# A change to a kernel

A Trainium2 kernel in raw Bass. Each change is traced through the code before it is run; then its result is given, and at the end why.

## The inputs

From the reference program:

~~~python
D_MODEL = 1024
BATCH = 1
SEQ = 256
DEPTH = 2
HEAD_DIM = 64
A_WIDTH = D_MODEL // 2
A_HEADS = A_WIDTH // HEAD_DIM
DILATED_BRANCHES = ((128, 1), (512, 4), (2048, 16))
BLOCK = 128
B_WIDTH = D_MODEL // 2
B_GROUPS = 4
B_GROUP_CH = B_WIDTH // B_GROUPS
CHUNK = 128
C_WIDTH = D_MODEL // 2
CONV_WIDTH = 31
D_WIDTH = D_MODEL // 2
D_HEADS = D_WIDTH // HEAD_DIM
N_BUCKETS = 32
MAX_DISTANCE = 2048
N_GROUPS = 4
EXPERTS_PER_GROUP = 4
N_EXPERTS = N_GROUPS * EXPERTS_PER_GROUP
EXPERT_TOP_K = 2
D_EXPERT = D_MODEL // 2
EPS = 1e-6
NEG = -1e30
N_EVEN = (DEPTH + 1) // 2
N_ODD = DEPTH // 2
DEPTH_2 = 1
GRID_W = 64
D_A = D_MODEL
A_BLOCKS = 16
A_BW = D_A // A_BLOCKS
CONV_W = 4
RG_C = 8.0
N_HEADS = 16
D_B = N_HEADS * HEAD_DIM
WIN_R = 8
WIN_C = 16
IN_SPLITS = (D_A, D_A, D_B, D_B, D_B, D_B, D_MODEL, D_MODEL)
IN_COLS = sum(IN_SPLITS)
_drawn_inputs = setup_inputs
def setup_inputs(seed=0):
    out = dict(first_inputs(seed))
    for name, value in second_inputs(seed + 1).items():
        if name != "x":
            out[name + "_2"] = value
    return out
def setup_inputs(seed=0):
    import zlib
    import numpy as np
    out = dict(_drawn_inputs(seed))
    spreads = {}
    factors = {'ev_gmlp_ln_g': 3.842,
     'ev_gmlp_ln_b': 8.0,
     'ev_b_s': 2.827,
     'od_b_dw': 7.937,
     'od_conv_ln_g': 2.678,
     'od_conv_ln_b': 8.0,
     'moe_b_group': 8.0,
     'moe_b_router': 8.0,
     'g_pre_2': 3.391,
     'b_r_f_2': 50.764,
     'b_i_f_2': 29.635,
     'b_r_b_2': 59.419,
     'b_i_b_2': 29.833,
     'rpb_2': 8.0,
     'g_final_2': 8.53,
     'conv_b_2': 4.234}
    for name, (base, spread) in spreads.items():
        noise = np.random.default_rng([zlib.crc32(name.encode()), seed]).standard_normal(out[name].shape)
        drawn = base * np.exp(spread * noise) if base else spread * noise
        out[name] = __import__('jax').numpy.asarray(drawn.astype(out[name].dtype))
    for name, factor in factors.items():
        out[name] = (out[name] * factor).astype(out[name].dtype)
    return out
~~~

## The kernel

This version passes the check below. Parts that the changes do not touch are left out, as marked.

~~~python
from contextlib import ExitStack
import numpy as np
import concourse.bass as bass
from concourse import mybir
F32 = mybir.dt.float32
BF16 = mybir.dt.bfloat16
I32 = mybir.dt.int32
ALU = mybir.AluOpType
ACT = mybir.ActivationFunctionType
AX = mybir.AxisListType.X
P = 128
D = 1024
KT = D // P
S = 256
TT = S // P
HW = 512
# ... lines 17 to 21 left out
PAIRS = EXPERTS // 2
# ... lines 23 to 25 left out
CONV = 31
PAD = CONV - 1
ADA_SEG = 12
TWO_A, TWO_B = 5, 4
N_ADA = 2 * ADA_SEG + 6
GRID = 64
WIN = 16
# ... lines 33 to 36 left out
K_ID, K_GE, K_LT, K_ONE, K_NEG, K_NAM, K_IOTA, K_W = 0, 128, 256, 384, 512, 640, 704, 832
K_END = 836
K2_MULT, K2_LE, K2_END = 0, 256, 384
def tables():
# ... lines 41 to 43 left out
    a[:, K_GE:K_GE + P] = i[:, None] >= i[None, :]
    a[:, K_LT:K_LT + P] = i[:, None] < i[None, :]
    a[:, K_ONE:K_ONE + P] = 1.0
    a[:, K_NEG:K_NEG + P] = np.where(i[:, None] < i[None, :], 0.0, NEG)
    col = i % GRID
    first = np.clip(col - WIN // 2, 0, GRID - WIN)
    kc = np.arange(GRID)
    inside = (kc[None] >= first[:, None]) & (kc[None] < first[:, None] + WIN)
# ... lines 52 to 69 left out
def stream():
    u = [("ada", n) for n in range(4)]
    u += [("ev", 0), ("ada", 4), ("ev", 1), ("ada", 5), ("ev", 2)]
    u += [("ev", 4), ("ada", 6), ("ev", 3), ("ada", 7)]
# ... lines 74 to 81 stand in the diff
    u += [("pa", 0), ("pa", 1), ("in", 15), ("pb", 0), ("pb", 1), ("wo", 0), ("wo", 1)]
    return u
def program(nc, a, out):
    ctx = ExitStack()
    with ctx:
        named = {}
        def sem(name):
            if name not in named:
                named[name] = ctx.enter_context(nc.semaphore(name))
            return named[name]
# ... lines 92 to 97 left out
        cv = sb("cv", [P, CV_END])
        mod = sb("mod", [P, N_ADA * 4])
        kc = sb("kc", [P, K_END])
        gate_bc = sb("gate_bc", [P, D])
        ada_part = sb("ada_part", [P, HW])
        c_rep = sb("c_rep", [P, 2, KT, 32])
        gs = sb("gs", [P, 5, 2, KT])
        small = sb("small", [P, 64])
# ... lines 106 to 115 left out
        ps = [ctx.enter_context(nc.psum_tensor(f"bank{n}", [P, 512], F32)) for n in range(8)]
        def at(kb, *shape):
            n = int(np.prod(shape))
            v = arena[:, int(kb * 256):int(kb * 256) + n]
            if len(shape) == 2:
                v = v.rearrange("p (a b) -> p a b", b=shape[1])
            if len(shape) == 3:
                v = v.rearrange("p (a b c) -> p a b c", b=shape[1], c=shape[2])
            return v
        xn = at(0, TT, D)
        hT = at(8, KT, S)
        oT = at(16, KT, S)
        qT, kT, v_tok = at(24, 4, S), at(28, 4, S), at(32, TT, HW)
        gv, uT = at(36, TT, HW), at(40, 4, S)
        lng_bc, lnb_bc, bs_bc = at(44, HW), at(46, HW), at(48, 4, P)
        wsT, ws_raw = at(50, 4, P), at(52, 4, P)
        onehot, rel_ext, bias_rows = at(54, 384), at(55.5, 8), at(56, 384)
        stage = at(57.5, 4, P)
        bias_a = at(76, 8, S)
        k2 = at(84, K2_END)
        pr = at(60.5, 2, 512)
        prT = at(64.5, 512)
# ... lines 138 to 144 stand in the diff
        x_cur, g_cur, silu_g = at(56, KT, P), at(60, S), at(61, HW)
        hid, hidT, y_pair = at(64, HW), at(66, 4, P), at(68, D)
        o_w = [at(24, 4096), at(40, 4096), at(56, 4096)]
        o_hidT, o_silu = at(16, 4, S), at(20, 4, S)
        fn_bc = at(72, D)
        zbT = at(0, KT, S)
        xa_raw = at(36, KT, 3 + S)
        gaT = at(36, KT, S)
        xc = at(44.5, KT, S)
        gbT = at(44.5, KT, S)
        yaT = at(52.5, KT, S)
        rg_t, rg_ti, rg_root = ([at(66.5 + 2 * n + w, S) for w in range(2)] for n in range(3))
        rg_u, rg_hf, rg_hb, rg_inv, rg_dec = (at(kb, S) for kb in (72.5, 73.5, 74.5, 82, 83))
        bias_n = at(76, 2, 2, 6 * GRID)
        rg_w = at(84, 2, 4, P)
        gf_bc = at(24, D)
        ident = kc[:, K_ID:K_ID + P]
        ge = kc[:, K_GE:K_GE + P]
        lt = kc[:, K_LT:K_LT + P]
        ones = kc[:, K_ONE:K_ONE + P]
        neg_diag = kc[:, K_NEG:K_NEG + P]
        bias_dram = nc.dram_tensor("bias_rows_dram", (8, P, 384), F32, kind="Internal").ap()
        rpb_dram = nc.dram_tensor("rpb_rows_dram", (16, GRID, 7, P), F32, kind="Internal").ap()
        rpb_pad = at(32, 7, P)
        def bc(ap, shape):
            return ap.to_broadcast(shape)
# ... lines 171 to 175 left out
        for name in ("ev0 ev1 ev2 ev4 ev3 mixA gateA evo0 evo1 gateB "
                     "od0 od1 od2 od3 od4 gateC odo0 odo1 gateD "
# ... lines 178 to 180 left out
        unit_of = {f"{kind}{i}": n for n, (kind, i) in enumerate(units) if kind != "moe"}
        def full_at(eng, name, b):
# ... lines 183 to 186 left out
            elif b:
# ... lines 188 to 191 left out
            return ps[k], bank_free[k]
        def taken(eng, name):
            n = dense[name]
            for b in range(2):
# ... lines 196 to 201 stand in the diff
                self.eng, self.sem, self.n = eng, sem(name), 0
            def __call__(self, ins):
                ins.then_inc(self.sem, 1)
                self.n += 1
            def wait(self):
                self.eng.wait_ge(self.sem, self.n)
        SUMSQ, RSTD, NEGMAX, DEN, RDEN, BN, MV = 0, 2, 4, 8, 12, 16, 30
        w_of = {
            "ev": a["ev_w_in"][0], "evo": a["ev_w_out"][0], "od": a["od_w_in"][0], "odo": a["od_w_out"][0],
# ... lines 211 to 222 left out
        for j in range(4):
            rows.append((2 * P + CONV * j, a["od_w_dw"][0, :, j * P:(j + 1) * P], CONV))
# ... lines 225 to 230 left out
        def _(sp):
# ... lines 232 to 242 left out
            while n < len(units):
                kind, i = units[n]
                if kind == "moe":
                    w_gate, w_up, w_down = (a[f"moe_w_{w}"][i] for w in ("gate", "up", "down"))
                    first = moe_start[i]
                    with sp.Fori(0, PAIRS) as j:
                        for m, (w, e) in enumerate([(w_gate, 0), (w_gate, 1), (w_up, 0), (w_up, 1),
                                                    (w_down, 0), (w_down, 1)]):
                            s = (first + m) % RING
                            sp.wait_ge(unit_done, j * RING + (first + m - RING + 1))
# ... lines 253 to 267 left out
        def _(pe):
# ... lines 269 to 280 left out
            def by_channel(name, rhs):
                w = weights()
                for b in range(2):
                    k0 = bank_of(name, b)
                    for t in range(2):
                        c = (2 * b + t) * P
                        for k in range(KT):
                            mm = pe.matmul(ps[k0][:, t * S:(t + 1) * S], w[:, k, c:c + P], rhs[:, k, :],
                                           start=(k == 0), stop=(k == KT - 1))
                    mm.then_inc(unit_done if b else bank_full[k0], 1)
# ... lines 291 to 295 left out
                        mm = pe.matmul(ps[k0][:, :], lhs[:, k, b * P:(b + 1) * P], w[:, k, :],
                                       start=(k == 0), stop=(k == KT - 1))
                    mm.then_inc(unit_done if b else bank_full[k0], 1)
            ada = [0, 0]
# ... lines 300 to 322 stand in the diff
                pe.wait_ge(sem("diag_ready"), "ABCDE".index(name[-1]) + 1)
                for b in range(2):
                    k0 = bank_of(name, b)
                    pe.matmul(ps[k0][:, :], ones, gate_bc[:, b * 512:(b + 1) * 512], start=True, stop=True)\
                      .then_inc(bank_full[k0], 1)
            def turn_x(r):
                pe.wait_ge(sem("xn_ready_act"), r + 1)
                pe.wait_ge(sem("xn_ready_dve"), r + 1)
                for b in range(4):
                    for k in (2 * b, 2 * b + 1):
                        for t in range(TT):
                            o = (k % 2) * S + t * P
                            mm = pe.transpose(ps[b][:, o:o + P], xn[:, t, k * P:(k + 1) * P], ident)
# ... lines 336 to 340 left out
            for n, (lo, rows) in enumerate(((0, P), (P, 116), (CV_DW, 124), (CV_CW2, 32))):
                mm = pe.transpose(ps[5][:, n * P:n * P + rows], stage[0:rows, n, :], ident[0:rows, 0:rows])
# ... lines 343 to 349 left out
            for g in range(4):
                mm = pe.transpose(ps[6][:, g * P:(g + 1) * P], ws_raw[:, g, :], ident)
            mm.then_inc(sem("ws_full"), 1)
            for n in range(4):
                ada_main()
                ada_columns()
            turn_x(0)
            head = [0]
# ... lines 358 to 366 stand in the diff
                    pe.matmul(bank[:, 0:S], q[:, P:S], k[:, :], start=True, stop=True)
# ... lines 368 to 374 stand in the diff
                mm.then_inc(sem("scores_full"), 1)
            def turn(n, kind):
# ... lines 377 to 385 stand in the diff
                    if kind == "dilated":
                        blocks = [p[:, S:S + P], p[:, 0:P], p[:, P:S]]
                    else:
                        blocks = [p[:, 0:P], p[:, S:S + P], p[:, P:S], p[:, S + P:2 * S]]
                    for m, blk in enumerate(blocks):
                        mm = pe.transpose(ps[5][:, m * P:(m + 1) * P], blk, ident)
# ... lines 392 to 398 stand in the diff
                    pe.matmul(o, vt[:, 0, :], rhs[:, 0:S], start=True, stop=False)
                    mm = pe.matmul(o, vt[:, 1, :], rhs[:, S:2 * S], start=False, stop=True)
                else:
                    pe.matmul(o, vt[:, 0, :], rhs[:, 0:S], start=True, stop=True)
                    mm = pe.matmul(o[:, P:S], vt[:, 1, :], rhs[:, S:S + P], start=False, stop=True,
                                   skip_group_check=True)
# ... lines 405 to 414 stand in the diff
                    values(base + h - lo, h, kind)
                    after(h)
            def experts(layer):
                first = moe_start[layer]
                taken(pe, "gateB" if layer == 0 else "gateD")
                pe.wait_ge(sem("rw_loaded"), 16 * 7 * (layer + 1))
                for t in range(TT):
                    for k in range(KT):
                        mm = pe.matmul(ps[4][:, 20 * t:20 * t + 20], hT[:, k, t * P:(t + 1) * P], rw[:, k, :],
# ... lines 424 to 428 left out
                pe.matmul(ps[5][:, 16:32], ones, mask[:, 0, :], start=True, stop=False)
                pe.matmul(ps[5][:, 16:32], lt, mask[:, 1, :], start=False, stop=True)
                pe.matmul(ps[5][:, 32:48], ones, mask[:, 0, :], start=True, stop=False)
                pe.matmul(ps[5][:, 32:48], ones, mask[:, 1, :], start=False, stop=True)\
                  .then_inc(sem("rank_full"), 1)
                pe.wait_ge(sem("over_ready"), layer + 1)
                pe.matmul(ps[4][:, 0:32], ones, rt[:, 576:608], start=True, stop=True)\
# ... lines 436 to 438 left out
                for b in range(4):
                    mm = pe.matmul(ps[b][:, :], zero[:, 0:P], zero, start=True, stop=True, skip_group_check=True)
                def landed(m, j):
                    n = first + m
# ... lines 443 to 479 left out
                def scatter(j):
                    for t in range(TT):
                        for half in range(2):
                            mm = pe.matmul(ps[2 * t + half][:, :], g_cur[:, t * P:(t + 1) * P],
                                           y_pair[:, half * 512:(half + 1) * 512], start=False, stop=True,
                                           skip_group_check=True)
# ... lines 486 to 575 left out
            ada_columns()
            for name in ("ev0", "ev1", "ev2"):
                taken(pe, name)
            def between_a(h):
                if h == 0:
                    by_token("ev4", hT)
                elif h == 1:
                    by_channel("ev3", hT)
                elif h > TWO_A:
                    ada_columns()
# ... lines 586 to 597 left out
                if h == 5:
                    gate_rows("gateA")
            def after_a(h):
                ada_columns()
                if h >= TWO_A:
                    ada_main()
            heads(0, 8, "dilated", between_a, after_a, lambda h: ada_main())
            ada_columns()
            pe.wait_ge(sem("o_taken"), 8)
            pe.wait_ge(sem("o_b_ready"), 1)
            by_token("evo0", oT)
            by_token("evo1", oT)
            turn_x(1)
            gate_rows("gateB")
# ... lines 612 to 647 stand in the diff
            ada_main()
            ada_columns()
            by_token("odo1", oT)
            turn_x(3)
            gate_rows("gateD")
# ... lines 653 to 655 left out
            by_channel("in0", hT)
            by_channel("in1", hT)
            by_channel("in4", hT)
            by_channel("in6", hT)
            by_token("in8", hT)
# ... lines 661 to 672 left out
            def between_c(h):
                recurrence_gates(h, 0)
                if h in between_near:
                    by_channel(between_near[h], hT)
            heads(0, 8, "near", between_c, lambda h: recurrence_gates(h, 1))
            by_channel("in5", hT)
            by_channel("in7", hT)
            by_token("in9", hT)
# ... lines 681 to 697 left out
        def _(act):
            step = Steps(act, "act_steps")
            act.dma_start(x[:, :, :], a["x"].rearrange("b (t p) d -> p (b t) d", p=P)).then_inc(sem("x_loaded"), 16)
            act.dma_start(kc[:, :], a["k_main"]).then_inc(sem("kc_loaded"), 16)
# ... lines 702 to 708 left out
            act.copy(cv[:, CV_DW:CV_DW + 124], ps[5][:, 2 * P:2 * P + 124])
            act.copy(cv[:, CV_CW2:CV_END], ps[5][:, 3 * P:3 * P + 32]).then_inc(sem("cv_ready"), 1)
            act.wait_ge(sem("cv_ready"), 1)
            for n, c0 in enumerate((CV_C, CV_C2)):
                ins = act.activation(c_rep[:, n, :, :], bc(cv[:, c0:c0 + KT].unsqueeze(2), [P, KT, 32]), ACT.Silu)
            ins.then_inc(sem("c_ready"), 1)
            step(act.activation(rgt[:, 0:16], cv[:, CV_LF:CV_LF + 16], ACT.Abs))
            step.wait()
            act.activation(rgt[:, 0:16], rgt[:, 0:16], ACT.Exp, scale=-1.0).then_inc(sem("lam_exp_ready"), 1)
            act.wait_ge(sem("bias_full"), 1)
            act.copy(bias_rows[0:8, :], ps[5][0:8, 0:384]).then_inc(sem("bias_rows_ready"), 1)
            def square(s):
                for t in range(TT):
                    ins = act.activation(xn[:, t, :], x[:, t, :], ACT.Square,
                                         accum_out=small[:, SUMSQ + t:SUMSQ + t + 1])
                ins.then_inc(sem("sumsq_ready"), 1)
            def root(v, ready, done, n=1):
                act.wait_ge(sem(ready), n)
                act.activation(v, v, ACT.Sqrt).then_inc(sem(done), 1)
            def norm_root(s):
                root(small[:, RSTD:RSTD + 2], "ms_ready", "root_ready", s + 1)
            def normalise(s, r):
                norm_root(s)
                act.wait_ge(sem("rstd_ready"), s + 1)
                act.activation(xn[:, 1, :], x[:, 1, :], ACT.Copy, scale=small[:, RSTD + 1:RSTD + 2])\
                   .then_inc(sem("xn_ready_act"), 1)
            def turned(r):
                act.wait_ge(sem("gain_ready"), r + 1)
                sh = (0, 24, 48, 72, 96)[r]
                for b in (0, 2):
                    act.wait_ge(sem("turned"), 4 * r + b + 1)
                    for k in (2 * b, 2 * b + 1):
                        ins = act.activation(hT[:, k, :], ps[b][:, (k % 2) * S:(k % 2 + 1) * S], ACT.Identity,
                                             bias=mod[:, sh + k:sh + k + 1], scale=gs[:, r, 0, k:k + 1])
                ins.then_inc(sem("hT_act"), 1)
            parts = [0]
# ... lines 745 to 752 stand in the diff
                act.activation(dst, v, func, scale=scale).then_inc(free, 1)
            def both(name, dst, func=ACT.Copy, scale=1.0):
                take(name, 0, dst[:, 0:2, :], func, scale)
                take(name, 1, dst[:, 2:4, :], func, scale)
# ... lines 757 to 760 left out
            def softmax_exp(kind):
# ... lines 762 to 765 left out
                width = (S, P) if kind == "dilated" else (S, S)
                for m in range(2):
                    c = NEGMAX + 2 * (n % 2) + m
                    kw = {} if kind == "dilated" else {
                        "accum_out": small[:, DEN + 2 * (n % 2) + m:DEN + 2 * (n % 2) + m + 1]}
                    ins = act.activation(p[:, m * S:m * S + width[m]], p[:, m * S:m * S + width[m]], ACT.Exp,
                                         bias=small[:, c:c + 1], **kw)
                ins.then_inc(sem("exp_ready"), 1)
            def softmaxes(n):
                return n if n < 8 else n - 8
            def softplus_parts():
# ... lines 777 to 799 stand in the diff
            def experts(layer):
                done = PAIRS * layer
                first = moe_start[layer]
                act.wait_ge(sem("route_max_ready"), 2 * layer + 1)
                act.activation(rt[:, 40:48], rt[:, 40:48], ACT.Exp).then_inc(sem("route_exp_ready"), 1)
                act.wait_ge(sem("route_max_ready"), 2 * layer + 2)
                act.activation(rt[:, 48:50], rt[:, 48:50], ACT.Exp).then_inc(sem("route_exp_ready"), 1)
                def tokens_taken(j):
                    sh = (24, 72)[layer]
                    act.wait_ge(sem("gather_full"), 2 * j + (2 * done + 1))
                    for k in range(4):
                        ins = act.activation(x_cur[:, k, :], ps[6][:, k * P:(k + 1) * P], ACT.Identity,
                                             bias=mod[:, sh + k:sh + k + 1],
                                             scale=gs[:, 2 * layer + 1, 0, k:k + 1])
                    ins.then_inc(sem("x_cur_act"), 1)
                def pair(j, last=False):
                    act.wait_ge(unit_done, j * 6 + (first + 2))
# ... lines 817 to 820 left out
                    act.copy(hidT[:, :, :], ps[4][:, :].rearrange("p (a b) -> p a b", b=P)).then_inc(sem("hidT_ready"), 1)
# ... lines 822 to 824 left out
                    act.copy(g_cur, ps[5][:, 0:S]).then_inc(sem("g_cur_ready"), 1)
                    act.wait_ge(sem("down_full"), j + (done + 1))
                    act.copy(y_pair[:, 0:512], ps[6][:, :]).then_inc(sem("y_pair_act"), 1)
# ... lines 828 to 850 left out
            for n in range(4):
                ada_part_copy()
            turned(0)
            take("ev0", 0, qT[:, 0:2, :], scale=0.125)
            ada_part_copy()
            take("ev1", 0, kT[:, 0:2, :])
            ada_part_copy()
            take("ev2", 0, v_tok[:, 0, :])
            softmax_exp("dilated")
            for h in range(8):
# ... lines 861 to 864 left out
                elif h == 1:
                    both("ev3", uT, ACT.Gelu_apprx_tanh)
                if h == 1:
                    root(small[:, MV + 4:MV + 6], "gv_var_ready", "gv_root_ready")
                if h == 5:
                    gate_rows("gateA")
                turned_probs(h, 384)
                ada_part_copy()
                head_out(h, h, 0)
                if h >= TWO_A:
                    ada_part_copy()
# ... lines 876 to 879 left out
            gate_rows("gateB")
            experts(0)
            overflow(0)
            act.wait_ge(sem("x_ready"), 2)
            square(2)
            normalise(2, 2)
# ... lines 886 to 911 stand in the diff
                                     bias=cv[:, CV_LNB + ct:CV_LNB + ct + 1], scale=cv[:, CV_LNG + ct:CV_LNG + ct + 1])
            ins.then_inc(sem("o_c_ready"), 1)
            ada_part_copy()
# ... lines 915 to 918 left out
            gate_rows("gateD")
# ... lines 920 to 935 left out
            tokens("in8", v_tok)
            def half_tanh(name, dst, signal=None):
                for b in range(2):
                    if signal is None:
                        take(name, b, dst[:, 2 * b:2 * b + 2, :], ACT.Tanh, 0.5)
                        continue
                    src, _ = full_at(act, name, b)
                    act.activation(dst[:, 2 * b:2 * b + 2, :], src[:, :].rearrange("p (a b) -> p a b", b=S),
                                   ACT.Tanh, scale=0.5).then_inc(sem(signal), 1)
            def recurrence(ct, way):
# ... lines 946 to 950 left out
                hr, hi = 16 + 16 * way + ct, 24 + 16 * way + ct
# ... lines 952 to 1002 left out
        def _(dve):
            step = Steps(dve, "dve_steps")
            def stt(out_, in0, scalar, in1, op0, op1):
                return dve.scalar_tensor_tensor(out_, in0, scalar, in1, op0, op1)
            def ttr(out_, in0, in1, op0, op1, start, acc):
                return dve.tensor_tensor_reduce(out_, in0, in1, 1.0, start, op0, op1, acc)
            def rstd(s):
                dve.wait_ge(sem("sumsq_ready"), s + 1)
                dve.tensor_scalar(small[:, RSTD:RSTD + 2], small[:, SUMSQ:SUMSQ + 2], 1.0 / D, EPS,
                                  ALU.mult, ALU.add).then_inc(sem("ms_ready"), 1)
                dve.wait_ge(sem("root_ready"), s + 1)
                dve.reciprocal(small[:, RSTD:RSTD + 2], small[:, RSTD:RSTD + 2]).then_inc(sem("rstd_ready"), 1)
                dve.wait_ge(sem("rstd_ready"), s + 1)
            def normalise(s):
                rstd(s)
                dve.tensor_scalar(xn[:, 0, :], x[:, 0, :], small[:, RSTD:RSTD + 1], None, ALU.mult)\
                   .then_inc(sem("xn_ready_dve"), 1)
            def gain(r):
                sc = (8, 32, 56, 80, 104)[r]
                g = (CV_N1, CV_N2, CV_N1 + 8, CV_N2 + 8, CV_GPRE)[r]
                dve.wait_ge(sem("ada_ready"), (4, 10, 16, 22, 28)[r])
                stt(gs[:, r, 0, :], mod[:, sc:sc + 8], 1.0, cv[:, g:g + 8], ALU.add, ALU.mult)\
                   .then_inc(sem("gain_ready"), 1)
            def turned(r):
                dve.wait_ge(sem("gain_ready"), r + 1)
                sh = (0, 24, 48, 72, 96)[r]
                for b in (1, 3):
                    dve.wait_ge(sem("turned"), 4 * r + b + 1)
                    for k in (2 * b, 2 * b + 1):
                        ins = dve.tensor_scalar(hT[:, k, :], ps[b][:, (k % 2) * S:(k % 2 + 1) * S],
                                                gs[:, r, 0, k:k + 1], mod[:, sh + k:sh + k + 1], ALU.mult, ALU.add)
                ins.then_inc(sem("hT_dve"), 1)
            cols = [0]
# ... lines 1036 to 1043 stand in the diff
                v = src[:, :].rearrange("p (a b) -> p a b", b=dst.shape[2]) if len(dst.shape) == 3 else src[:, :]
                dve.tensor_scalar(dst, v, scale, None, ALU.mult).then_inc(free, 1)
            def diagonals(name):
                n = "ABCDE".index(name[-1])
                c0 = (16, 40, 64, 88, 112)[n]
                dve.wait_ge(sem("ada_ready"), (6, 12, 18, 24, 30)[n])
                for k in range(KT):
                    ins = dve.tensor_scalar(gate_bc[:, k * P:(k + 1) * P], ident, mod[:, c0 + k:c0 + k + 1], None,
                                            ALU.mult)
                ins.then_inc(sem("diag_ready"), 1)
            def gate_rows(name, scale=1.0):
                src, free = full_at(dve, name, 1)
                dve.tensor_scalar(gate_bc[:, 512:1024], src[:, :], scale, None, ALU.mult).then_inc(free, 1)
# ... lines 1057 to 1074 left out
            def score_max(kind):
                n = head[0]
                h = n if kind == "dilated" else n - 16
                dve.wait_ge(sem("scores_full"), n + 1)
                bank, p = ps[6 + n % 2], pr[:, n % 2, :]
                c = NEGMAX + 2 * (n % 2)
                if kind == "dilated":
# ... lines 1082 to 1085 left out
                for m, (cut, bias) in enumerate(both):
                    step(ttr(p[:, cut], bank[:, cut], bias, ALU.add, ALU.max, -3e38, small[:, c + m:c + m + 1]))
                step.wait()
                dve.tensor_scalar(small[:, c:c + 2], small[:, c:c + 2], -1.0, None, ALU.mult)\
                   .then_inc(sem("max_ready"), 1)
            def score_probs(kind):
# ... lines 1092 to 1095 left out
                cuts = (slice(0, S), slice(S, S + P) if kind == "dilated" else slice(S, 2 * S))
                if kind == "dilated":
                    many = (k2[:, K2_MULT:K2_MULT + S], k2[:, K2_MULT + P:K2_MULT + S])
                    for m in range(2):
                        step(ttr(p[:, cuts[m]], p[:, cuts[m]], many[m], ALU.mult, ALU.add, 0.0,
                                 small[:, d + m:d + m + 1]))
                    step.wait()
                step(dve.reciprocal(small[:, r:r + 2], small[:, d:d + 2]))
                step.wait()
                for m in range(2):
                    ins = dve.tensor_scalar(p[:, cuts[m]], p[:, cuts[m]], small[:, r + m:r + m + 1], None, ALU.mult)
                ins.then_inc(sem("probs_ready"), 1)
            def diag_blocks(t):
                return bass.AP(t.tensor, t.offset, [list(t.ap[0]), [S, 2], [1, P]])
            def softplus():
                n = head[0]
# ... lines 1112 to 1129 stand in the diff
                step.wait()
                eq = rt[:, at_ + 2:at_ + 10].rearrange("p (t e) -> p t e", e=4)
                step(dve.tensor_tensor(eq, vals, bc(m.unsqueeze(2), [P, TT, 4]), ALU.is_equal))
                step.wait()
                step(dve.tensor_tensor(eq, eq, bc(kc[:, K_W:K_W + 4].unsqueeze(1), [P, TT, 4]), ALU.mult))
# ... lines 1135 to 1138 left out
                step(dve.tensor_tensor(out_, eq, bc(km.unsqueeze(2), [P, TT, 4]), ALU.is_equal))
                step.wait()
                return m
            def late_list(layer):
# ... lines 1143 to 1147 left out
                step(dve.tensor_tensor_scan(place, ones[:, 0:EXPERTS], has, 0.0, ALU.mult, ALU.add))
# ... lines 1149 to 1153 left out
                count = kc[:, K_IOTA:K_IOTA + EXPERTS]
                step(dve.tensor_tensor(at_place, bc(place.unsqueeze(1), n), bc(count.unsqueeze(2), n), ALU.is_equal))
# ... lines 1156 to 1158 left out
                step(stt(at_place, bc(count.unsqueeze(1), n), -1.0, at_place, ALU.add, ALU.mult))
# ... lines 1160 to 1164 left out
            def route(layer):
# ... lines 1166 to 1194 left out
                dve.tensor_tensor(e2, m2, m1, ALU.subtract).then_inc(sem("route_max_ready"), 1)
# ... lines 1196 to 1258 left out
            def experts(layer):
                done, first = PAIRS * layer, moe_start[layer]
# ... lines 1261 to 1290 left out
                def pair(j, last=False):
# ... lines 1292 to 1295 left out
                    dve.wait_ge(unit_done, j * 6 + (first + 4))
# ... lines 1297 to 1302 left out
                    dve.wait_ge(unit_done, j * 6 + (first + 6))
# ... lines 1304 to 1330 left out
            def overflow(layer, some):
# ... lines 1332 to 1334 left out
                dve.tensor_copy(small[:, 52:53], small[:, RSTD:RSTD + 1]).then_inc(sem("x_ready"), 1)
            def late_experts(layer):
                with dve.Fori(0, LATE) as j:
                    there = dve.value_load(late[0:1, layer, 0, bass.ds(j, 1)], min_val=0, max_val=1)
                    with dve.If(there > 0):
# ... lines 1340 to 1364 left out
                        dve.memset(small[:, 60:61], 0.0).then_inc(sem(f"o_steps{layer}"), 1)
# ... lines 1366 to 1411 left out
            for h in range(8):
# ... lines 1413 to 1442 left out
                if h == 3:
                    taken(dve, "ev3")
                    for b in range(2):
                        src, free = full_at(dve, "mixA", b)
                        o = oT[:, 4 + 2 * b:6 + 2 * b, :]
                        for g in range(2):
                            ins = dve.tensor_tensor(o[:, g, :].rearrange("p (t c) -> p t c", c=P),
                                                    src[:, g * S:(g + 1) * S].rearrange("p (t c) -> p t c", c=P),
                                                    bc(bs_bc[:, 2 * b + g, :].unsqueeze(1), [P, TT, P]), ALU.add)
# ... lines 1452 to 1461 left out
                    diagonals("gateA")
                if h == 5:
                    gate_rows("gateA")
                ada_cols()
            ada_cols()
# ... lines 1467 to 1470 left out
            diagonals("gateB")
            turned(1)
            gate_rows("gateB")
            taken(dve, "gateB")
            overflow(0, experts(0))
            dve.wait_ge(sem("rpb_sent"), 16)
            normalise(2)
            gain(2)
# ... lines 1479 to 1484 stand in the diff
            step.wait()
            def taps(two, lo, hi):
                for j in range(lo, hi):
                    for ct in (two, two + 1):
                        w = cv[:, CV_DW + CONV * ct + j:CV_DW + CONV * ct + j + 1]
                        if j == 0:
                            ins = dve.tensor_scalar(cacc[:, ct, :], hcT[:, ct, 0:S], w,
                                                    cv[:, CV_BDW + ct:CV_BDW + ct + 1], ALU.mult, ALU.add)
                        else:
# ... lines 1494 to 1531 stand in the diff
            gain(3)
            normalise(3)
            diagonals("gateD")
            turned(3)
            gate_rows("gateD")
# ... lines 1537 to 1540 left out
            for t in range(TT):
                ins = stt(x[:, t, :], x[:, t, :], small[:, RSTD + t:RSTD + t + 1], fn_bc, ALU.mult, ALU.mult)
# ... lines 1543 to 1553 left out
            for j in range(4):
                for ct in range(KT):
                    w = cv[:, CV_CW2 + 8 * j + ct:CV_CW2 + 8 * j + ct + 1]
                    if j == 0:
                        ins = dve.tensor_scalar(xc[:, ct, :], xa_raw[:, ct, 0:S], w,
                                                cv[:, CV_CB2 + ct:CV_CB2 + ct + 1], ALU.mult, ALU.add)
                    else:
                        if ct == 0:
                            step.wait()
                        ins = stt(xc[:, ct, :], xa_raw[:, ct, j:j + S], w, xc[:, ct, :], ALU.mult, ALU.add)
# ... lines 1564 to 1566 left out
            def silu(name, b, dst, n):
                src, free = full_at(dve, name, b)
                dve.wait_ge(sem("z_tanh"), n + 1)
                stt(dst, dst, 1.0, src[:, :].rearrange("p (a b) -> p a b", b=S), ALU.add, ALU.mult).then_inc(free, 1)
            def recurrence(ct, way):
                n = 2 * ct + way
                t, t_i, root, u, h_f, h_b, inv, dec = (rg_t[way], rg_ti[way], rg_root[way], rg_u, rg_hf, rg_hb,
# ... lines 1574 to 1583 left out
                dve.tensor_tensor(u, root, t_i, ALU.mult).then_inc(sem("rg_u_ready"), 1)
# ... lines 1585 to 1592 left out
                if way:
# ... lines 1594 to 1596 left out
                    stt(yaT[:, ct, :], h_f, 0.5, yaT[:, ct, :], ALU.mult, ALU.mult).then_inc(sem("ya_ready"), 1)
# ... lines 1598 to 1630 left out
            def gated(name, i, g, last):
                for b in range(2):
# ... lines 1633 to 1635 left out
                    stt(gv_, gv_, 1.0, v, ALU.add, ALU.mult).then_inc(free, 1)
# ... lines 1637 to 1651 left out
            dve.wait_ge(sem("o_taken"), 32)
            for i in range(2):
                taken(dve, f"in{10 + i}")
            stt(oT[:, :, :], oT[:, :, :], 0.5, zbT[:, :, :], ALU.mult, ALU.mult).then_inc(sem("yb_ready"), 1)
# ... lines 1656 to 1670 left out
        def _(pool):
# ... lines 1672 to 1774 left out
~~~

## The check

Each version is built for the chip and then run in the instruction-level simulator with its race detector on. The run must end, and the outputs must be finite and agree with the reference within bounds. A version can fail by a data race, a semaphore race, a deadlock, NaN or inf, wrong values, a read of memory that it has not written, or a refusal by the build. The simulator fills memory that was never written with NaN and refuses most reads of bytes that still belong to an earlier tile.

## Change 1, to the kernel above

~~~diff
--- before.py
+++ after.py
@@ -74,8 +74,10 @@
     u += [("ada", n) for n in range(8, 17)]
     u += [("evo", 0), ("evo", 1)]
     u += [("moe", 0)] * (6 * PAIRS)
-    u += [("od", 0), ("od", 1), ("od", 2), ("od", 3), ("od", 4)]
-    u += [("ada", n) for n in range(17, 29)]
+    for i in range(4):
+        u += [("od", i), ("ada", 17 + 2 * i), ("ada", 18 + 2 * i)]
+    u += [("od", 4)]
+    u += [("ada", n) for n in range(25, 29)]
     u += [("odo", 0), ("ada", 29), ("odo", 1)]
     u += [("moe", 1)] * (6 * PAIRS)
     u += [("in", n) for n in (0, 1, 4, 6, 8, 2, 3, 10, 11, 12, 13, 5, 7, 9, 14)]
@@ -138,7 +140,8 @@
         aT, glT, hcT = at(36, 4, S), at(40, 4, S), at(44, 4, PAD + S)
         cacc, csq = at(48.5, 4, S), at(52.5, 4, S)
         crs = at(56.5, S)
-        z_sb, e_sb, sp_sb, att_sb = at(60.5, 2, 384), at(63.5, 2, 384), at(66.5, 2, 384), at(69.5, 2, 384)
+        e_sb, sp_sb, att_sb = at(63.5, 2, 384), at(66.5, 2, 384), at(69.5, 2, 384)
+        ada_part_b, neg_ge, neg_ones = at(72.5, HW), at(82, P), at(82.5, P)
         rt = at(24, 1024)
         is_slot = at(28, TT, 2, P)
         pick, pick_g = at(30, TT, P), at(31, TT, P)
@@ -196,6 +199,11 @@
                 eng.wait_ge(bank_free[2 * (n % 2) + b], n // 2 + 1)
         between_near = {0: "in2", 1: "in3", 2: "in10", 3: "in11", 5: "in12", 6: "in13",
                         8: "in14", 10: "pa0", 12: "pa1", 14: "in15"}
+        def ada_place(n):
+            second = n in (18, 20, 22, 24)
+            return (ps[5], ada_part_b) if second else (ps[4], ada_part)
+        def stick_bank(n):
+            return ps[5 + n % 3]
         block = ctx.enter_context(nc.Block())
         class Steps:
             def __init__(self, eng, name):
@@ -300,23 +308,27 @@
             def ada_main():
                 n = ada[0]
                 ada[0] += 1
+                bank, _ = ada_place(n)
                 w = weights()
-                if n:
+                if bank is ps[5]:
+                    pe.wait_ge(sem("ada_ready"), n - 1)
+                elif n:
                     pe.wait_ge(sem("ada_ready"), n)
                 else:
                     pe.wait_ge(sem("c_ready"), 1)
                 for r in range(2):
                     for g in range(4):
-                        mm = pe.matmul(ps[4][32 * g:32 * g + 32, :], c_rep[:, n // (2 * ADA_SEG), 4 * r + g, :],
+                        mm = pe.matmul(bank[32 * g:32 * g + 32, :], c_rep[:, n // (2 * ADA_SEG), 4 * r + g, :],
                                        w[:, 4 * r + g, :], start=(r == 0), stop=(r == 1),
                                        tile_position=(0, 32 * g))
                 mm.then_inc(unit_done, 1)
             def ada_columns():
                 n = ada[1]
                 ada[1] += 1
+                bank, part = ada_place(n)
                 pe.wait_ge(sem("ada_part_taken"), n + 1)
                 for c in range(4):
-                    mm = pe.matmul(ps[4][:, c:c + 1], ada_part[:, c * P:(c + 1) * P], ones[:, 0:1],
+                    mm = pe.matmul(bank[:, c:c + 1], part[:, c * P:(c + 1) * P], ones[:, 0:1],
                                    start=True, stop=True)
                 mm.then_inc(sem("ada_cols_full"), 1)
             def gate_rows(name):
@@ -358,9 +370,10 @@
             def scores(h, rows, kind):
                 n = head[0]
                 head[0] += 1
-                bank = ps[6 + n % 2]
+                bank = stick_bank(n) if kind == "stick" else ps[6 + n % 2]
+                deep = 3 if kind == "stick" else 2
                 if n >= 2:
-                    pe.wait_ge(sem("o_taken"), n - 1)
+                    pe.wait_ge(sem("o_taken"), n - deep + 1)
                 p0 = 64 * (h % 2)
                 q, k = qT[p0:p0 + 64, h // 2 % 4, :], kT[p0:p0 + 64, h // 2 % 4, :]
                 if kind == "dilated":
@@ -368,7 +381,8 @@
                     mm = pe.matmul(bank[:, S:S + P], q[:, 0:P], k[:, 0:P], start=True, stop=True)
                 elif kind == "stick":
                     pe.matmul(bank[:, 0:S], k[:, 0:P], q[:, :], start=True, stop=True)
-                    mm = pe.matmul(bank[:, S:S + P], k[:, P:S], q[:, P:S], start=True, stop=True)
+                    mm = pe.matmul(bank[:, S:S + P], k[:, P:S], q[:, P:S], start=False, stop=True,
+                                   skip_group_check=True)
                 else:
                     pe.matmul(bank[:, 0:S], q[:, 0:P], k[:, :], start=True, stop=True)
                     mm = pe.matmul(bank[:, S:2 * S], q[:, P:S], k[:, :], start=True, stop=True)
@@ -377,9 +391,15 @@
                 pe.wait_ge(sem("probs_ready"), n + 1)
                 if kind == "stick":
                     sp_h = sp_sb[:, n % 2, :]
-                    pe.matmul(ps[5][:, 0:S], ge, sp_h[:, 0:S], start=True, stop=True)
-                    pe.matmul(ps[5][:, P:S], ones, sp_h[:, S:S + P], start=False, stop=True, skip_group_check=True)
-                    mm = pe.matmul(ps[5][:, S:S + P], ge, sp_h[:, S:S + P], start=True, stop=True)
+                    bank = stick_bank(n)
+                    diag = bank[:, :].rearrange("p (a b) -> p a b", b=S)[:, :, 0:P]
+                    pe.matmul(diag, ident, bc(neg_diag.unsqueeze(1), [P, 2, P]), start=False, stop=True,
+                              skip_group_check=True)
+                    pe.matmul(bank[:, 0:S], neg_ge, sp_h[:, 0:S], start=False, stop=True, skip_group_check=True)
+                    pe.matmul(bank[:, S:S + P], neg_ge, sp_h[:, S:S + P], start=False, stop=True,
+                              skip_group_check=True)
+                    mm = pe.matmul(bank[:, P:S], neg_ones, sp_h[:, S:S + P], start=False, stop=True,
+                                   skip_group_check=True)
                     mm.then_inc(sem("probsT_full"), 1)
                 else:
                     p = pr[:, n % 2, :]
@@ -392,7 +412,8 @@
                     mm.then_inc(sem("probsT_full"), 1)
             def values(n, h, kind):
                 pe.wait_ge(sem("probsT_ready"), n + 1)
-                bank, vt = ps[6 + n % 2], v_tok[:, :, 64 * (h % 8):64 * (h % 8) + 64]
+                bank = stick_bank(n) if kind == "stick" else ps[6 + n % 2]
+                vt = v_tok[:, :, 64 * (h % 8):64 * (h % 8) + 64]
                 rhs = att_sb[:, n % 2, :] if kind == "stick" else prT
                 o = bank[64 * (h % 2):64 * (h % 2) + 64, 0:S]
                 if kind == "near":
@@ -405,10 +426,12 @@
                 mm.then_inc(sem("o_full"), 1)
             def heads(lo, hi, kind, between, after=lambda h: None, mid=lambda h: None):
                 base = head[0]
-                scores(lo, 0, kind)
+                ahead = 2 if kind == "stick" else 1
+                for h in range(lo, lo + ahead):
+                    scores(h, 0, kind)
                 for h in range(lo, hi):
-                    if h + 1 < hi:
-                        scores(h + 1, 0, kind)
+                    if h + ahead < hi:
+                        scores(h + ahead, 0, kind)
                     between(h)
                     turn(base + h - lo, kind)
                     mid(h)
@@ -612,36 +635,36 @@
             experts(0)
             overflow(0)
             turn_x(2)
-            by_channel("od0", hT)
-            by_channel("od1", hT)
-            by_channel("od2", hT)
-            by_channel("od3", hT)
+            for name in ("od0", "od1", "od2", "od3"):
+                by_channel(name, hT)
+                if name != "od0":
+                    ada_columns()
+                    ada_columns()
+                ada_main()
+                ada_main()
             by_token("od4", hT)
+            ada_columns()
+            ada_columns()
             for name in ("od2", "od3", "od4"):
                 taken(pe, name)
             def mid_b(h):
-                if h > TWO_B:
+                if h % 2 == 0:
+                    ada_main()
+                else:
                     ada_columns()
-                if h == 5:
+                if h == 1:
                     pe.wait_ge(sem("conv_ready"), 1)
                     for ct in range(4):
                         mm = pe.matmul(ps[2][:, 0:S], ones, cacc[:, ct, :], start=(ct == 0), stop=(ct == 3))
                     mm.then_inc(sem("mean_full"), 1)
-                if h == 6:
+                if h == 3:
                     pe.wait_ge(sem("csq_ready"), 1)
                     for ct in range(4):
                         mm = pe.matmul(ps[2][:, S:2 * S], ones, csq[:, ct, :], start=(ct == 0), stop=(ct == 3))
                     mm.then_inc(sem("var_full"), 1)
-                ada_main()
-                if h == 7:
-                    pe.wait_ge(sem("crs_ready"), 1)
-                    gate_rows("gateC")
-            def after_b(h):
-                ada_columns()
-                if h >= TWO_B:
-                    ada_main()
-            heads(0, 8, "stick", lambda h: None, after_b, mid_b)
-            ada_columns()
+            heads(0, 8, "stick", lambda h: None, lambda h: None, mid_b)
+            pe.wait_ge(sem("crs_ready"), 1)
+            gate_rows("gateC")
             pe.wait_ge(sem("o_taken"), 16)
             pe.wait_ge(sem("o_c_ready"), 1)
             by_token("odo0", oT)
@@ -745,8 +768,9 @@
             def ada_part_copy():
                 n = parts[0]
                 parts[0] += 1
+                bank, part = ada_place(n)
                 act.wait_ge(unit_done, unit_of[f"ada{n}"] + 1)
-                act.copy(ada_part[:, :], ps[4][:, :]).then_inc(sem("ada_part_taken"), 1)
+                act.copy(part[:, :], bank[:, :]).then_inc(sem("ada_part_taken"), 1)
             def take(name, b, dst, func=ACT.Copy, scale=1.0):
                 src, free = full_at(act, name, b)
                 v = src[:, :].rearrange("p (a b) -> p a b", b=dst.shape[2]) if len(dst.shape) == 3 else src[:, :]
@@ -777,23 +801,24 @@
                 n = head[0]
                 head[0] += 1
                 act.wait_ge(sem("scores_full"), n + 1)
-                bank, b = ps[6 + n % 2], n % 2
-                act.copy(z_sb[:, b, :], bank[:, 0:384])
+                bank, b = stick_bank(n), n % 2
                 step(act.activation(e_sb[:, b, :], bank[:, 0:384], ACT.Abs))
                 step.wait()
                 step(act.activation(e_sb[:, b, :], e_sb[:, b, :], ACT.Exp, scale=-1.0))
                 step.wait()
                 act.activation(e_sb[:, b, :], e_sb[:, b, :], ACT.Ln, bias=1.0).then_inc(sem("log_ready"), 1)
             def stick_exp(n):
-                act.wait_ge(sem("stick_arg_ready"), n - 8 + 1)
-                act.activation(att_sb[:, n % 2, :], att_sb[:, n % 2, :], ACT.Exp).then_inc(sem("probsT_ready"), 1)
+                act.wait_ge(sem("probsT_full"), n + 1)
+                act.activation(att_sb[:, n % 2, :], stick_bank(n)[:, 0:384], ACT.Exp)\
+                   .then_inc(sem("probsT_ready"), 1)
             def turned_probs(n, width):
                 act.wait_ge(sem("probsT_full"), n + 1)
                 act.copy(prT[:, 0:width], ps[5][:, 0:width]).then_inc(sem("probsT_ready"), 1)
             def head_out(n, h, first):
                 act.wait_ge(sem("o_full"), n + 1)
                 p0 = 64 * (h % 2)
-                act.copy(oT[p0:p0 + 64, first + h // 2, :], ps[6 + n % 2][p0:p0 + 64, 0:S]).then_inc(sem("o_taken"), 1)
+                bank = stick_bank(n) if first else ps[6 + n % 2]
+                act.copy(oT[p0:p0 + 64, first + h // 2, :], bank[p0:p0 + 64, 0:S]).then_inc(sem("o_taken"), 1)
             def gate_rows(name, scale=1.0):
                 src, free = full_at(act, name, 0)
                 act.activation(gate_bc[:, 0:512], src[:, :], ACT.Copy, scale=scale).then_inc(free, 1)
@@ -886,26 +911,33 @@
             turned(2)
             act.wait_ge(sem("rpb_sent"), 16)
             both("od0", aT)
+            ada_part_copy()
+            ada_part_copy()
             both("od1", glT, ACT.Tanh, 0.5)
+            ada_part_copy()
+            ada_part_copy()
             both("od2", qT, scale=0.125)
+            ada_part_copy()
+            ada_part_copy()
             both("od3", kT)
+            ada_part_copy()
+            ada_part_copy()
             tokens("od4", v_tok)
+            act.preload_act_table_set("natural_log_exp_and_others")
+            softplus_parts()
             softplus_parts()
             for h in range(8):
                 stick_exp(8 + h)
-                if h < 7:
+                if h < 6:
                     softplus_parts()
-                if h == 6:
+                if h % 2 == 0:
+                    ada_part_copy()
+                if h == 2:
                     act.wait_ge(sem("centred"), 1)
                     act.activation(csq[:, :, :], cacc[:, :, :], ACT.Square).then_inc(sem("csq_ready"), 1)
-                ada_part_copy()
-                if h == 6:
-                    root(crs, "cvar_ready", "croot_ready")
-                if h == 7:
-                    gate_rows("gateC")
                 head_out(8 + h, h, 4)
-                if h >= TWO_B:
-                    ada_part_copy()
+            root(crs, "cvar_ready", "croot_ready")
+            gate_rows("gateC")
             act.wait_ge(sem("conv_normed"), 1)
             for ct in range(4):
                 ins = act.activation(oT[:, ct, :], cacc[:, ct, :], ACT.Silu,
@@ -1036,8 +1068,9 @@
             def ada_cols():
                 n = cols[0]
                 cols[0] += 1
+                bank, _ = ada_place(n)
                 dve.wait_ge(sem("ada_cols_full"), n + 1)
-                stt(mod[:, 4 * n:4 * n + 4], ps[4][:, 0:4], 1.0 / 32, cv[:, 4 * n:4 * n + 4], ALU.mult, ALU.add)\
+                stt(mod[:, 4 * n:4 * n + 4], bank[:, 0:4], 1.0 / 32, cv[:, 4 * n:4 * n + 4], ALU.mult, ALU.add)\
                    .then_inc(sem("ada_ready"), 1)
             def take(name, b, dst, scale=1.0):
                 src, free = full_at(dve, name, b)
@@ -1112,18 +1145,10 @@
                 head[0] += 1
                 b = n % 2
                 dve.wait_ge(sem("log_ready"), n - 8 + 1)
-                step(stt(sp_sb[:, b, :], z_sb[:, b, :], 0.0, e_sb[:, b, :], ALU.max, ALU.add))
+                step(stt(sp_sb[:, b, :], stick_bank(n)[:, 0:384], 0.0, e_sb[:, b, :], ALU.max, ALU.add))
                 step.wait()
                 v = diag_blocks(sp_sb[:, b, :])
                 dve.tensor_tensor(v, v, bc(lt.unsqueeze(1), [P, 2, P]), ALU.mult).then_inc(sem("probs_ready"), 1)
-            def stick_arg(n):
-                b = n % 2
-                dve.wait_ge(sem("probsT_full"), n + 1)
-                step(dve.tensor_tensor(att_sb[:, b, :], z_sb[:, b, :], ps[5][:, 0:384], ALU.subtract))
-                step.wait()
-                v = diag_blocks(att_sb[:, b, :])
-                dve.tensor_tensor(v, v, bc(neg_diag.unsqueeze(1), [P, 2, P]), ALU.add)\
-                   .then_inc(sem("stick_arg_ready"), 1)
             def first_max(vals, width, at_, out_):
                 m = rt[:, at_:at_ + 2]
                 step(dve.tensor_reduce(m, vals, AX, ALU.max))
@@ -1479,6 +1504,10 @@
             turned(2)
             dve.memset(hcT[:, :, 0:PAD], 0.0)
             step(dve.tensor_scalar(cv[:, CV_DW:CV_DW + 124], cv[:, CV_DW:CV_DW + 124], 0.5, None, ALU.mult))
+            for v, c0 in ((neg_ge, K_GE), (neg_ones, K_ONE)):
+                step(dve.tensor_scalar(v, kc[:, c0:c0 + P], -1.0, None, ALU.mult))
+            ada_cols()
+            ada_cols()
             taken(dve, "od0")
             taken(dve, "od1")
             step(stt(hcT[:, :, PAD:PAD + S], glT[:, :, :], 1.0, aT[:, :, :], ALU.add, ALU.mult))
@@ -1494,38 +1523,40 @@
                             dve.wait_ge(step.sem, step.n - (1 if j > lo else 0))
                             ins = stt(cacc[:, ct, :], hcT[:, ct, j:j + S], w, cacc[:, ct, :], ALU.mult, ALU.add)
                         step(ins)
-            taps(0, 0, CONV)
+            taps(0, 0, 18)
+            ada_cols()
+            ada_cols()
+            taps(0, 18, CONV)
+            taps(2, 0, 11)
+            ada_cols()
+            ada_cols()
+            taps(2, 11, CONV)
+            step.wait()
+            dve.tensor_copy(small[:, 53:54], small[:, 52:53]).then_inc(sem("conv_ready"), 1)
+            ada_cols()
+            ada_cols()
+            diagonals("gateC")
+            softplus()
             softplus()
             for h in range(8):
-                stick_arg(8 + h)
-                if h > TWO_B:
-                    ada_cols()
-                if h < 7:
+                if h < 6:
                     softplus()
-                if h < 5:
-                    taps(2, 7 * h, min(7 * h + 7, CONV))
-                if h == 4:
-                    step.wait()
-                    dve.tensor_copy(small[:, 53:54], small[:, 52:53]).then_inc(sem("conv_ready"), 1)
-                if h == 5:
+                if h == 1:
                     dve.wait_ge(sem("mean_full"), 1)
                     stt(cacc[:, :, :], bc(ps[2][:, 0:S].unsqueeze(1), [P, 4, S]), -1.0 / HW, cacc[:, :, :],
                         ALU.mult, ALU.add).then_inc(sem("centred"), 1)
-                if h == 6:
+                if h == 4:
                     dve.wait_ge(sem("var_full"), 1)
                     dve.tensor_scalar(crs, ps[2][:, S:2 * S], 1.0 / HW, EPS, ALU.mult, ALU.add)\
                        .then_inc(sem("cvar_ready"), 1)
-                    dve.wait_ge(sem("croot_ready"), 1)
-                    dve.reciprocal(crs, crs).then_inc(sem("crs_ready"), 1)
-                    dve.wait_ge(sem("crs_ready"), 1)
-                    dve.tensor_tensor(cacc[:, :, :], cacc[:, :, :], bc(crs.unsqueeze(1), [P, 4, S]), ALU.mult)\
-                       .then_inc(sem("conv_normed"), 1)
-                if h == 5:
-                    diagonals("gateC")
-                if h == 7:
-                    gate_rows("gateC")
-                ada_cols()
-            ada_cols()
+                if h % 2 == 1:
+                    ada_cols()
+            dve.wait_ge(sem("croot_ready"), 1)
+            dve.reciprocal(crs, crs).then_inc(sem("crs_ready"), 1)
+            dve.wait_ge(sem("crs_ready"), 1)
+            dve.tensor_tensor(cacc[:, :, :], cacc[:, :, :], bc(crs.unsqueeze(1), [P, 4, S]), ALU.mult)\
+               .then_inc(sem("conv_normed"), 1)
+            gate_rows("gateC")
             ada_cols()
             taken(dve, "gateC")
             add_mixed(("odo0", "odo1"), (pr[:, 0, :], pr[:, 1, :]))
~~~

### Trace

**Step 1. The hunks in order.**
- `stream`: od0-3 each followed by two ada units (17-24), then od4, ada 25-28.
- Arena: `z_sb` leaves; `ada_part_b` at 72.5, `neg_ge` at 82, `neg_ones` at 82.5.
- `ada_place`: 18, 20, 22, 24 use ps[5] and `ada_part_b`, others ps[4]. `stick_bank(n)` = ps[5 + n % 3].
- PE `ada_main`/`ada_columns`: bank by place; ps[5] mains wait `ada_ready` ≥ n-1.
- PE `scores`: stick uses three banks, wait `o_taken` ≥ n-2, second matmul `start=False`.
- PE `turn`: the stick argument is accumulated in the score bank.
- `values`, `heads`: stick bank; two heads ahead.
- PE body: ada work among the od units; conv sums at h=1 and h=3; gateC after the heads.
- ACT: part copies by place, Exp from PSUM, new order, table preload.
- DVE: softplus from PSUM, `stick_arg` gone, taps and `ada_cols` moved ahead of the heads.

**Step 2. Arena.** `att_sb` has 2·384·4 = 3072 bytes, 69.5 to 72.5. `ada_part_b` has 2048 bytes, 72.5 to 74.5. `neg_ge` is 82 to 82.5 and `neg_ones` 82.5 to 83. `bias_n` has 6 KiB from 76 and ends at 82. `bias_a` covers 76 to 84 but serves the dilated heads, whose `o_taken` ≥ 8 precedes evo0. No printed stick-phase buffer overlaps. DVE writes both negated tables before its first `probs_ready` of the phase, and PE reads them after that wait.

**Step 3. Ada unit order.** Stream: od0, 17, 18, od1, 19, 20, od2, 21, 22, od3, 23, 24, od4, 25-28. PE issues od0, main 17, 18; od1, columns 17, 18, main 19, 20; od2, columns 19, 20, main 21, 22; od3, columns 21, 22, main 23, 24; od4, columns 23, 24. The orders agree. Mains 25-28 run at h=0, 2, 4, 6, columns at h=1, 3, 5, 7, and ACT copies at even h. DVE takes 17-24 in four pairs, 25-28 at odd h. Counts match.

**Step 4. Reuse within the ada work.** Main 19 (ps[4]) waits `ada_ready` ≥ 19, so 17 and 18 are read. Main 20 (ps[5]) waits ≥ 19, which covers 18. Main 24 waits ≥ 23, which covers 22. For `ada_part_b`, copy 20 waits for `unit_done` of main 20, and that main waited for DVE's read of column 18. This chain is ordered.

**Step 5. Score bank rotation.** n=8 takes 5+2 = ps[7], n=9 ps[5], n=10 ps[6], n=11 ps[7], n=15 ps[5]. n=11 waits `o_taken` ≥ 9, which is head 8 out of ps[7]; n=15 waits ≥ 13, which is head 12 out of ps[5]. n=8, 9, 10 wait for 6, 7, 8, all already met before evo0. So reuse between stick heads holds, while the first trips' waits say nothing about other users of ps[5].

**Step 6. Who used ps[5] before n=9?** The last user is ada 24: `ada_place(24)` returns ps[5]. PE writes `bank[:, c:c + 1]` for c = 0..3, and DVE reads it with `stt(mod[:, 4 * n:4 * n + 4], bank[:, 0:4], ...)`, then increments `ada_ready` to 25. PE next runs `taken` for od2, od3, od4, then `scores(0)` into ps[7] and `scores(1)` into ps[5][:, 0:S], columns 0 to 3 included. Does any wait require `ada_ready` ≥ 25 first?

- `scores` has only `pe.wait_ge(sem("o_taken"), n - deep + 1)`, 7 for n=9, long met.
- `taken` waits on `bank_free`, and the printed takers of od2 and od3 are ACT's `both(...)`; od4 goes to ACT's `tokens`. That helper's body is left out, but it is an ACT routine. The printed DVE body has no take of od4.
- ACT on this path waits for `unit_done` and full banks, which PE supplies. Its part copies 23 and 24 need mains 23 and 24, and those need only `ada_ready` 23.
- The first wait for 25 is `ada_main()` 25 in `mid_b(0)`, behind scores 8, 9 and 10 and turn 8.

Nothing closes the question.

**Step 7. Timing of that read.** After pair (21, 22) DVE runs `taps(2, 11, CONV)`, 20 taps times two tiles = 40 instructions, then pair (23, 24). Once 22 is read, PE can run mains 23 and 24, od4, columns and scores. The two streams are free to meet in either order. If PE wins, its `start=True` scores overwrite columns 0-3 and `mod[:, 96:100]` takes score data. Even without the overwrite, one bank is written by PE and read by DVE with no semaphore between; the Trainium skill's PSUM page says such access must be guarded by bank and quadrant.

**Step 8. Accumulation in `turn`.** The first score matmul clears the bank's bits and sets columns 0-255. The second, without start, finds columns 256-383 clear and overwrites. The diagonal add covers 0-127 and 256-383, both set. `neg_ge` is added to 0-255 and 256-383, `neg_ones` to 128-255, matching the old sum with its sign turned. `ident` times `neg_diag` gives 0 or -1e30, finite. The PSUM page's flag rules bear this out. ACT's Abs and DVE's max read the bank before `probs_ready`, so these writes are ordered after them.

**Step 9. Double buffers.** `e_sb` slot 0 is rewritten for n=10 after `stick_exp(8)`, which waits `probsT_full` ≥ 9; that follows DVE's softplus of 8. `sp_sb` slot 0 is rewritten after `log_ready` 3, posted after the same wait, so turn 8 has read it. `att_sb` slot 0 for n=10 waits `probsT_full` 11; PE matmuls complete in program order, so values(8) is finished.

**Step 10. Progress.** PE h=1 waits `conv_ready`, set before DVE's heads. DVE h=1 waits `mean_full`, needing turn(9), whose softplus is done already. Main 26 waits `ada_ready` 26, given at DVE h=1. `csq_ready` at PE h=3 comes from ACT h=2, after `centred` at DVE h=1. `var_full` at DVE h=4 comes from PE h=3. `crs` root, reciprocal and gateC follow the loops. No cycle appears. `preload_act_table_set` is a name these lines do not define; nothing can be concluded from it.

**Step 11. Weighing.** The only fault found is ps[5]: DVE's read of ada 24's columns against PE's scores for n=9. It is unordered on every schedule, and a race detector reports it before any output comparison. Wrong modulation values would be a consequence. The forecast is a data race.

Verdict before the run: it fails with a data race (chance of passing: 7 in 100).

### Result

The version failed with a data race.

~~~text
PsumBankConflict: PSUM bank conflict (core 0): DVE READ(bank5) and the earlier PE WRITE(bank5) both use PSUM bank 5, partitions 0-31, and nothing orders them: the earlier instruction is PE instruction #1471 and engine DVE is only synchronized with PE instructions through #1467.
Prior Instruction I-2284 :  PE Matmult out=[dt.float32@bank5_set+256:[[512, 128], [1, 128]]] in=[dt.float32@arena_set+1448064:[[22528, 64], [1, 128]], dt.float32@arena_set+1449088:[[22528, 64], [1, 128]]] start_tensor_calc=False stop_tensor_calc=True tile_size=(64, 128) tile_position=(64, 0)  update:S[scores_full]++1
Current Instruction I-6402 : DVE TensorScalarPtr wait:S[ada_cols_full]>=25 out=[dt.float32@mod_set+96:[[120, 128], [1, 4]]] in=[dt.float32@bank5_set:[[512, 128], [1, 4]], 0.03125, dt.float32@cv_set+96:[[400, 128], [1, 4]]] op0=AluOpType.mult reverse0=False op1=AluOpType.add reverse1=False apply_transpose=False is_tensor_scalar_addr=False is_scalar_tensor_tensor=True is_tensor_tensor_scan=False negate_second_output=False  update:S[ada_ready]++1
~~~

## Trying a fix

Step 6 found this: the PE write to bank5 at +256 is the second matmul of `scores` for n=9; the DVE read at `mod_set+96`, waiting `ada_cols_full` 25, is ada 24's. That score needs a wait for `ada_ready` 25; `scores` can delay it alone, leaving n=8 early.

~~~diff
--- before.py
+++ after.py
@@ -373,4 +373,6 @@
                 bank = stick_bank(n) if kind == "stick" else ps[6 + n % 2]
                 deep = 3 if kind == "stick" else 2
+                if kind == "stick" and n == 9:
+                    pe.wait_ge(sem("ada_ready"), 25)
                 if n >= 2:
                     pe.wait_ge(sem("o_taken"), n - deep + 1)
~~~

DVE posts count 25 only after reading ada 24's columns, so no stick score can enter bank 5 before that read. The wait cannot close a cycle: PE has already issued columns 24, and DVE's taps and `ada_cols` before its heads need nothing from score 9. Later trips are covered by `o_taken`. A fault in left-out arena users or in the new accumulation order could still show, but the printed chains hold. Chance of passing: 85 in 100.

The patched version passed the check.

The run confirms that the added wait orders the pair and that no further fault shows in the simulator; the patched version was not run on a chip. The patch cures the fault. It gives up the overlap of DVE's remaining taps with scores 9 and 10 and with ACT's `softplus_parts()` for head 9, which waits for score 9. Turn 8 needs DVE's later softplus anyway. The same wait before `heads(0, 8, "stick", ...)` would also serve, but would hold score 8 too.

## Why change 1 failed

The deciding rule is in the message and in the Trainium skill's PSUM page: accesses of two engines to one bank and quadrant need a semaphore between them, whichever columns they touch. In the old kernel every ada unit used `ps[4]` and the stick scores used `ps[6 + n % 2]`, so the two never shared a bank.

On a chip. Simultaneous access raises `PSUM_COLLISION`, and if PE wins, its first matmul overwrites columns 0-3 before DVE reads them (not run).

The trace in hindsight. The forecast was right, and by the real cause. Step 6 decided it, and step 7 gave the delay on the DVE side. The message names the second matmul of that score; step 6 dwelt on the first, in the same bank.

Step 6 leaned in part on the left-out body of `tokens`; the message confirms that no such wait orders the pair. Step 10 left `preload_act_table_set` open; the patched version keeps that line, so the build accepts it.

To carry over. When a rotation of PSUM banks is widened and another use is placed in one of them, check the first trip on each bank: the rotation's own semaphore may already be met and say nothing about the other engine's last read or write there.
